# A change to a kernel

A Trainium2 kernel in raw Bass. Each change is traced through the code before it is run; then its result is given, and at the end why.

## The inputs

From the reference program:

~~~python
D_MODEL = 2048
BATCH = 1
SEQ = 256
DEPTH = 1
CHUNK = 64
N_MIXERS = 2
EPS = 1e-6
GLA_HEADS = 4
GLA_KEY_WIDTH = D_MODEL // 2
GLA_VAL_WIDTH = D_MODEL
GLA_DK = GLA_KEY_WIDTH // GLA_HEADS
GLA_DV = GLA_VAL_WIDTH // GLA_HEADS
GLA_GATE_RANK = 16
GLA_GATE_TEMP = 16.0
GLA_IN_WIDTH = 2 * GLA_KEY_WIDTH + 2 * GLA_VAL_WIDTH + GLA_GATE_RANK
S5_WIDTH = D_MODEL // 2
S5_GROUP = 16
S5_GROUPS = S5_WIDTH // S5_GROUP
S5_STATE = 64
S5_DT_MIN = 1e-3
S5_DT_MAX = 1e-1
S5_EIG_CLIP = -1e-4
MLP_HIDDEN = 4 * D_MODEL
N_HEADS = 8
HEAD_DIM = 128
ATTN_W = N_HEADS * HEAD_DIM
MOBA_BLOCK = 256
MOBA_TOPK = 3
MOBA_QCHUNK = 64
N_BUCKETS = 32
MAX_DISTANCE = 128
LRU_W = D_MODEL // 2
LRU_BLOCKS = 8
LRU_BW = LRU_W // LRU_BLOCKS
LRU_CONV = 4
LRU_C = 8.0
SC_W = D_MODEL // 2
SC_CONV = 3
D_FF = 4 * D_MODEL
N_BRANCH = 3
IN_SPLITS = (ATTN_W, ATTN_W, ATTN_W, LRU_W, LRU_W, SC_W, SC_W, SC_W, N_BRANCH * D_MODEL)
N_IN = sum(IN_SPLITS)
_drawn_inputs = setup_inputs
def setup_inputs(seed=0):
    out = dict(first_inputs(seed))
    for name, value in second_inputs(seed + 1).items():
        if name != "x":
            out[name + "_2"] = value
    return out
def setup_inputs(seed=0):
    import zlib
    import numpy as np
    out = dict(_drawn_inputs(seed))
    spreads = {}
    factors = {'gla_o_norm': 5.062,
     'mlp_norm': 2.989,
     'norm_mix_g_2': 2.793,
     'gate_b_2': 8.0,
     'rel_table_2': 6.578,
     'lru_ba_2': 64.0,
     'lru_bx_2': 28.693,
     'norm_mlp_g_2': 11.793,
     'final_g_2': 7.798,
     'lru_conv_b_2': 7.747}
    for name, (base, spread) in spreads.items():
        noise = np.random.default_rng([zlib.crc32(name.encode()), seed]).standard_normal(out[name].shape)
        drawn = base * np.exp(spread * noise) if base else spread * noise
        out[name] = __import__('jax').numpy.asarray(drawn.astype(out[name].dtype))
    for name, factor in factors.items():
        out[name] = (out[name] * factor).astype(out[name].dtype)
    return out
~~~

## The kernel

This version passes the check below. Parts that the changes do not touch are left out, as marked.

~~~python
from contextlib import ExitStack, contextmanager
import numpy as np
import concourse.bass as bass
from concourse import mybir
F32 = mybir.dt.float32
F32R = mybir.dt.float32r
ALU = mybir.AluOpType
ACT = mybir.ActivationFunctionType
AX_X = mybir.AxisListType.X
P = 128
T = 256
TT = T // P
D = 2048
KT = D // P
NB = 256
UK = 4
SLOTS = 4
PAIRS = KT // 2
EPS = 1e-6
HEADS, DK, DV, CHUNK = 4, 256, 512, 64
NCH = T // CHUNK
KEYW, VALW, RANK, TEMP = 1024, 2048, 16, 16.0
HID = 4 * D
NCK = HID // D
AH, AD = 8, 128
NBUCKET, MAXDIST = 32, 128
LW, CONV, SCONV = 1024, 4, 3
LKT = LW // P
NEG = -1e30
BW = 3 * P
STREAM = [("gk", 4, 4), ("gv", 8, 4), ("gq", 4, 4), ("gr", 8, 4), ("go", 8, 4), ("m1", 64, 4),
          ("q", 4, 4), ("k", 4, 4), ("v", 4, 4), ("xr", 4, 4), ("scc", 4, 4), ("scx", 4, 4),
          ("br", 4, 4), ("scb", 4, 4), ("mix", 48, 3), ("lo", 8, 4), ("m2", 64, 4)]
BLOCK0, ROUND0 = {}, {}
_b = _u = 0
# ... lines 36 to 39 left out
ROUNDS = _u // SLOTS
MIX_UNITS = (4, 2, 4, 2, 4, 2)
# ... lines 42 to 45 left out
ROWS = {}
# ... lines 47 to 52 left out
ROWS_A = _r
# ... lines 54 to 58 left out
ROWS_B = _r - P
CHUNK_PAIRS = [(0, 1), (0, 2), (0, 3), (1, 2), (1, 3), (2, 3)]
class Steps:
    def __init__(self, eng, sem):
        self.eng, self.sem, self.n, self.count = eng, sem, 0, 0
    def done(self, ins):
        ins.then_inc(self.sem, 1)
        self.n, self.count = self.n + 1, self.count + 1
        self.eng.wait_ge(self.sem, self.n)
    @contextmanager
    def loop(self, lo, hi, per):
        start, count = self.n, self.count
        with self.eng.Fori(lo, hi) as i:
            self.n = start + (i - lo) * per
            yield i
            assert self.count - count == per, (self.count - count, per)
        self.n, self.count = start + (hi - lo) * per, count + (hi - lo) * per
def bucket_rows():
    dist = (T - 1) - np.arange(BW)
    n = np.maximum(dist, 0)
    exact = NBUCKET // 2
    nf = np.maximum(n, 1).astype(np.float32)
    large = exact + (np.log(nf / np.float32(exact)) / np.float32(np.log(MAXDIST / exact))
                     * np.float32(NBUCKET - exact)).astype(np.int32)
    b = np.where(n < exact, n, np.minimum(large, NBUCKET - 1))
    b = np.where(dist < 0, NBUCKET, b)
    return (np.arange(NBUCKET + 1)[:, None] == b[None, :]).astype(np.float32)
def build(nc, a, out, scratch):
    ctx = ExitStack()
    top = [4352]
    def at(name, shape, dt=F32, offset=None):
        size = -(-int(np.prod(shape[1:])) * 4 // 32) * 32
        if offset is None:
            offset = top[0]
            top[0] += size
        return nc.alloc_sbuf_tensor_at(name, shape, dt, offset=offset)
    KB = 1024
    raw = at("raw", [P, SLOTS, UK, NB])
# ... lines 97 to 100 left out
    xres = at("xres", [P, KT, T])
    arena_z = top[0]
    mixs = at("mixs", [P, KT, 2, T], F32R)
    arena_g = top[0]
    ycs = at("ycs", [P, LKT, 2, T], F32R)
    lat = at("lat", [P, LKT, T])
    arena_m = top[0]
    mn = at("mn", [P, LKT, T])
    xtok = at("xtok", [P, TT, D], offset=arena_z)
    vtok = at("vtok", [P, TT, VALW], offset=arena_z)
    kT = at("kT", [P, 8, T], offset=arena_z + 16 * KB)
    qT = at("qT", [P, 8, T], offset=arena_z + 24 * KB)
    osb = at("osb", [P, KT, T], offset=arena_g)
    bias_rows = at("bias_rows", [P, AH, BW], offset=arena_h)
    wgs = at("wgs", [P, KT, 2, P], F32R, offset=arena_h + 12 * KB)
    keys_dec = at("keys_dec", [P, 2, 2, 6, CHUNK], offset=arena_h + 12 * KB)
    scores_sb = at("scores_sb", [P, 2, 2, T], offset=arena_h + 18 * KB)
    osq = at("osq", [P, 4, T], offset=arena_h + 22 * KB)
    wg_raw = at("wg_raw", [P, KT, RANK], offset=arena_h + 28 * KB)
    q2 = at("q2", [P, AH, T], offset=arena_z)
    k2 = at("k2", [P, AH, T], offset=arena_z + 8 * KB)
    v2 = at("v2", [P, TT, AH * AD], offset=arena_z + 16 * KB)
    skew = at("skew", [P, AH, T], offset=arena_z + 24 * KB)
    xc, cc = lat, mn
    attn = at("attn", [P, BW], offset=arena_g)
    attnT = at("attnT", [P, BW], offset=arena_g + 3 * KB // 2)
    gate_a = at("gate_a", [P, 2, T], offset=arena_g + 3 * KB)
    gate_x = at("gate_x", [P, 2, T], offset=arena_g + 5 * KB)
    lru_t = at("lru_t", [P, 2, T], offset=arena_g + 7 * KB)
    lru_a = at("lru_a", [P, 2, T], offset=arena_g + 9 * KB)
    lru_u = at("lru_u", [P, 2, T], offset=arena_g + 11 * KB)
    wax = at("wax", [P, 2, LKT, P], offset=arena_h + 16 * KB)
    ytok = at("ytok", [P, TT, D], offset=arena_z)
    corr = at("corr", [P, 2, 2, T])
    z = at("z", [P, 2, T])
    h = at("h", [P, 2, T])
    fo = at("fo", [P, 2, T])
    xpad = at("xpad", [P, 2, T + CONV - 1])
    sq = at("sq", [P, 2, 2, T])
    ssq = at("ssq", [P, 2, 2, T])
    rstd = at("rstd", [P, T])
    rres = at("rres", [P, T])
    rtmp = at("rtmp", [P, T])
    rcol = at("rcol", [P, TT])
    par = at("par", [P, 2 * P])
    stage = at("stage", [P, 2, P], offset=arena_g + 13 * KB)
    ident = at("ident", [P, P])
    ones = at("ones", [P, P])
    cst = at("cst", [P, 2])
    gmix = at("gmix", [P, KT])
    c8 = at("c8", [P, LKT])
    lam_t = at("lam_t", [P, 3, LKT])
    segm = at("segm", [P, LKT, T], offset=arena_g)
    dec = at("dec", [P, 6, LKT])
    btot = at("btot", [P, NCH, LKT])
    glow = at("glow", [RANK, T], offset=arena_g + 12 * KB)
    wgu = at("wgu", [RANK, KEYW], offset=arena_g + 8 * KB)
    onehot = at("onehot", [NBUCKET + 1, BW], offset=arena_h + 30 * KB)
    table = at("table", [NBUCKET + 1, AH])
    tbc = at("tbc", [NBUCKET + 1, AH, P], offset=arena_h + 24 * KB)
    amax = at("amax", [P, 2])
    asum = at("asum", [P, 2])
    ainv = at("ainv", [P, 2])
    assert top[0] <= 229344, top[0]
    def psum(name, shape):
        return ctx.enter_context(nc.psum_tensor(name, shape, F32))
    acc = psum("acc", [P, 2, 2, 2, T])
    flat = [psum(f"misc{i}", [P, 2 * T]) for i in range(4)]
    M = [m[:].rearrange("p (a b) -> p a b", a=2) for m in flat]
    def sem(name):
        return ctx.enter_context(nc.semaphore(name))
    raw_landed = [sem(f"raw_landed{i}") for i in range(SLOTS)]
    hi_done, lo_done, unit_used = sem("hi_done"), sem("lo_done"), sem("unit_used")
    corr_ready, main_read = sem("corr_ready"), sem("main_read")
    value_ready, hi_ready, split_done = sem("value_ready"), sem("hi_ready"), sem("split_done")
    f_in, f_out = sem("f_in"), sem("f_out")
    sq_ready, ssq_done, norm_mm = sem("sq_ready"), sem("ssq_done"), sem("norm_mm")
    std_done, rstd_done, ssq_clear = sem("std_done"), sem("rstd_done"), sem("ssq_clear")
    x_landed = [sem(f"x_landed{q}") for q in range(4)]
    par_landed, wg_landed, tab_landed = sem("par_landed"), sem("wg_landed"), sem("tab_landed")
    const_done, zero_done, table_ready = sem("const_done"), sem("zero_done"), sem("table_ready")
    gain_landed, par_mm, par_done, x_mm = sem("gain_landed"), sem("par_mm"), sem("par_done"), sem("x_mm")
    bias_mm, bias_copied, bias_out, skew_landed = (sem("bias_mm"), sem("bias_copied"),
                                                   sem("bias_out"), sem("skew_landed"))
    bias_free = sem("bias_free")
    wg_hi, wg_ready, glow_mm, glow_corr, glow_done = (sem("wg_hi"), sem("wg_ready"), sem("glow_mm"),
                                                      sem("glow_corr"), sem("glow_done"))
    gate_mm, gate_abs, gate_min, gate_ln = (sem("gate_mm"), sem("gate_abs"), sem("gate_min"),
                                            sem("gate_ln"))
    rcol_mm, rcol_done = sem("rcol_mm"), sem("rcol_done")
    suffix_done, suffix_exp, dec_diff, dec_done = (sem("suffix_done"), sem("suffix_exp"),
                                                   sem("dec_diff"), sem("dec_done"))
    kd_ready, sc_mm, sc_copied, o_mm, o_copied = (sem("kd_ready"), sem("sc_mm"), sem("sc_copied"),
                                                  sem("o_mm"), sem("o_copied"))
    osum_done, onorm_mm, ostd_done = sem("osum_done"), sem("onorm_mm"), sem("ostd_done")
    qk_mm, attn_max, attn_exp, attn_ready = (sem("qk_mm"), sem("attn_max"), sem("attn_exp"),
                                             sem("attn_ready"))
    at_mm, at_copied, pv_mm, ya_hi, ya_done = (sem("at_mm"), sem("at_copied"), sem("pv_mm"),
                                               sem("ya_hi"), sem("ya_done"))
    qkv_ready, xc_ready, wax_landed = sem("qkv_ready"), sem("xc_ready"), sem("wax_landed")
    ga_mm, gx_mm, ga_act, gx_act = sem("ga_mm"), sem("gx_mm"), sem("ga_act"), sem("gx_act")
    lru_v, lru_s, lru_done, lam_in, lam_out = (sem("lru_v"), sem("lru_s"), sem("lru_done"),
                                               sem("lam_in"), sem("lam_out"))
    y_mm, y_copied, y_scaled, out_done = sem("y_mm"), sem("y_copied"), sem("y_scaled"), sem("out_done")
    act_steps, dve_steps, pool_steps = sem("act_steps"), sem("dve_steps"), sem("pool_steps")
    def prm(name, j=0, n=1):
        r = ROWS[name][0] + j
        return par[:, bass.ds(r, n)] if not isinstance(r, int) else par[:, r:r + n]
    def bc(ap, n=2):
        return ap[:].unsqueeze(1).to_broadcast([P, n, T])
    def kt_of(t, k):
        return t[:, k] if isinstance(k, int) else t[:, bass.ds(k, 1)].squeeze(1)
    def pair(t, i):
        return t[:, bass.ds(2 * i, 2)] if not isinstance(i, int) else t[:, 2 * i:2 * i + 2]
    LAST = BLOCK0["m2"] + 63
    def mlp_walk(loop, name, up, down):
        b0, r0 = BLOCK0[name], ROUND0[name]
        def go(fn, c, p, **kw):
            half = 0 if fn is up else 8
            for g in range(2):
                i = 2 * p + g
                fn(c, i, b0 + 16 * c + half + i, r0 + 16 * c + half + i, g, **kw)
        go(up, 0, 0, first=True)
        with loop(1, 4, "up") as p:
            go(up, 0, p)
        with loop(0, 4, "down") as p:
            go(down, 0, p)
        with loop(1, NCK - 1, "chunk") as c:
            with loop(0, 4, "up") as p:
                go(up, c, p)
            with loop(0, 4, "down") as p:
                go(down, c, p)
        with loop(0, 4, "up") as p:
            go(up, NCK - 1, p)
        go(down, NCK - 1, 0, last=True)
        with loop(1, 3, "last") as p:
            go(down, NCK - 1, p, last=True)
        go(down, NCK - 1, 3, last=True)
    def straight_walk(names, fn):
        for name in names:
            n = next(k for s, k, _ in STREAM if s == name)
            for i in range(n):
                fn(name, i, BLOCK0[name] + i, ROUND0[name] + i, i % 2)
    def mix_walk(loop, fn):
        b0, r0 = BLOCK0["mix"], ROUND0["mix"]
        with loop(1, 5, "mix") as m:
            u = 0
            for s in range(2):
                for j, units in enumerate(MIX_UNITS):
                    g = (6 * s + j) % 2
                    fn(j, 2 * m + (s - 2), b0 + 12 * m + (6 * s + j - 12), r0 - 9 + 9 * m, u, units, g)
                    u += units
    def units_of(round_, first, n):
        return [(round_ + (first + k) // SLOTS, (first + k) % SLOTS) for k in range(n)]
    GLA_A = ["gk", "gv", "gq", "gr"]
    L2_A = ["q", "k", "v", "xr", "scc", "scx", "br", "scb"]
    w_cols = {"gk": ("gla_w_in", KEYW), "gv": ("gla_w_in", 2 * KEYW), "gq": ("gla_w_in", 0),
              "gr": ("gla_w_in", 2 * KEYW + VALW), "go": ("gla_w_out", 0),
              "q": ("w_in_2", 0), "k": ("w_in_2", 1024), "v": ("w_in_2", 2048),
              "xr": ("w_in_2", 3072), "br": ("w_in_2", 4096), "scb": ("w_in_2", 5120),
              "scc": ("w_in_2", 6144), "scx": ("w_in_2", 7168), "lo": ("w_out_2", 0)}
    block = ctx.enter_context(nc.Block())
    @block.sync
    def _(sp):
        def load(w, row, col, rnd, slot, free=False):
            src = w[bass.ds(row, UK * P), bass.ds(col, NB)].rearrange("(t p) n -> p t n", p=P)
            if not free and not (isinstance(rnd, int) and rnd == 0):
                sp.wait_ge(lo_done, SLOTS * (rnd - 1) + slot + 1)
            sp.dma_start(raw[:, slot], src).then_inc(raw_landed[slot], 16)
        def loop(lo, hi, _):
            return sp.Fori(lo, hi)
        def block_load(w, col, rnd):
            for u in range(4):
                load(w, UK * P * u, col, rnd, u)
# ... lines 275 to 280 left out
        sp.dma_start(wgu[:], a["gla_w_gate_up"]).then_inc(wg_landed, 16)
        for name, (r, k) in list(ROWS.items())[1:]:
            sp.dma_start(stage[r % P:r % P + k, r // P], a[name].rearrange("(r p) -> r p", p=P)).then_inc(par_landed, 16)
        def straight(name, i, b, rnd, g):
            if (name, i) == ("gk", 0):
                return
            w, col = w_cols[name]
            block_load(a[w], col + i * NB, rnd)
        straight_walk(GLA_A + ["go"], straight)
        def up(c, i, b, rnd, g, first=False):
            block_load(w_up[0], c * D + i * NB, rnd)
        def down(c, i, b, rnd, g, last=False):
            for u in range(4):
                load(w_up[1], c * D + UK * P * u, i * NB, rnd, u)
        w_up = (a["mlp_w_up"], a["mlp_w_down"])
        mlp_walk(loop, "m1", up, down)
        sp.wait_ge(bias_out, 16)
        sp.wait_ge(o_mm, HEADS)
        for hd in range(AH):
            src = scratch[hd * P * BW + P - 1:hd * P * BW + P - 1 + P * (BW - 1)]
            sp.dma_start(skew[:, hd], src.rearrange("(p n) -> p n", n=BW - 1)[:, 0:T]).then_inc(skew_landed, 16)
        def straight2(name, i, b, rnd, g):
            w, col = w_cols[name]
            block_load(a[w], col + i * NB, rnd)
            if (name, i) == ("k", 0):
                sp.wait_ge(unit_used, SLOTS * ROUND0["q"])
                for k, g in enumerate(("lru_wa_2", "lru_wx_2")):
                    sp.dma_start(wax[:, k], a[g].rearrange("g p n -> p g n")).then_inc(wax_landed, 16)
        straight_walk(L2_A, straight2)
        def mix(j, n, b, rnd, first, units, g):
            slots = units_of(rnd, first, units)
            if j % 2 == 0:
                for k, (r, s) in enumerate(slots):
                    load(a["w_in_2"], UK * P * k, 8192 + (j // 2) * D + n * NB, r, s)
            else:
                w = a[("w_attn_o_2", "w_lru_o_2", "w_sc_o_2")[j // 2]]
                load(w, UK * P, n * NB, *slots[1])
                load(w, 0, n * NB, *slots[0], free=True)
        mix_walk(loop, mix)
        straight_walk(["lo"], straight2)
        w_up = (a["w_mlp_up_2"], a["w_mlp_down_2"])
        mlp_walk(loop, "m2", up, down)
        for j in range(TT):
            for half in range(2):
                sp.wait_ge(y_scaled, 2 * j + half + 1)
                sp.dma_start(out[j * P:(j + 1) * P, half * 1024:half * 1024 + 1024],
                             ytok[:, j, half * 1024:half * 1024 + 1024]).then_inc(out_done, 16)
        sp.wait_ge(out_done, 64)
    @block.gpsimd
    def _(pool):
        own = Steps(pool, pool_steps)
        own.done(pool.memset(ident[:], 0.0))
        pool.affine_select(out=ident[:], in_=ident[:], compare_op=ALU.not_equal, fill=1.0, base=0,
                           pattern=[[-1, P]], channel_multiplier=1).then_inc(const_done, 1)
        pool.memset(ones[:], 1.0).then_inc(const_done, 1)
        pool.memset(cst[:, 0:1], EPS).then_inc(const_done, 1)
        pool.memset(cst[:, 1:2], 1.0).then_inc(const_done, 1)
        for norm in range(5):
            two = norm == 2
            if norm:
                pool.wait_ge(norm_mm, norm)
            own.done(pool.memset(ssq[:], 0.0))
            with pool.Fori(0, PAIRS) as i:
                pool.wait_ge(sq_ready, 8 * norm + i + 1)
                if norm:
                    pool.wait_ge(ssq_done, 8 * norm + i)
                else:
                    pool.wait_ge(ssq_done, i)
                for k in range(1 + two):
                    ins = pool.tensor_tensor(ssq[:, k], ssq[:, k], sq[:, k], ALU.add)
                ins.then_inc(ssq_done, 1)
            if norm == 0:
                pool.memset(wgs[:].bitcast(F32), 0.0).then_inc(zero_done, 1)
                own.done(pool.memset(table[:], NEG))
                pool.memset(xpad[:], 0.0).then_inc(zero_done, 1)
                own.done(pool.memset(segm[:], 1.0))
                first = segm[:].rearrange("p k (c s) -> p k c s", s=CHUNK)[:, :, :, 0:1]
                pool.memset(first, 0.0).then_inc(zero_done, 1)
                pool.wait_ge(zero_done, 3)
                pool.wait_ge(glow_mm, 1)
                pool.memset(scores_sb[CHUNK:P, :, 0, 0:CHUNK], 0.0)
                pool.memset(scores_sb[CHUNK:P, :, 1, P:P + CHUNK], 0.0).then_inc(zero_done, 1)
                pool.wait_ge(zero_done, 4)
    @block.tensor
    def _(pe):
        def loop(lo, hi, _):
            return pe.Fori(lo, hi)
        def gemm(b, units, g, x, ready, k0=0, tokens_out=False, mid=None, before=None, mid_unit=2):
            if not (isinstance(b, int) and b < 2):
                pe.wait_ge(main_read, b - 1)
            for u, (rnd, slot) in enumerate(units):
                if before:
                    before(u)
                pe.wait_ge(lo_done, SLOTS * rnd + slot + 1)
                for s, v in ready(u):
                    pe.wait_ge(s, v)
                for t in range(UK):
                    k = UK * u + t
                    start, stop = k == 0, (u == len(units) - 1 and t == UK - 1)
                    for j in range(2):
                        cols = slice(j * P, j * P + P)
                        if tokens_out:
                            pe.matmul(acc[:, g, j], x[:, k0 + k, 0, cols], wsp[:, slot, t], start=start,
                                      stop=False, skip_group_check=True)
                            ins = pe.matmul(acc[:, g, j, 1], x[:, k0 + k, 1, cols], wsp[:, slot, t, 0],
                                            start=False, stop=stop, skip_group_check=True)
                        else:
                            pe.matmul(acc[:, g, j], wsp[:, slot, t, 0, cols], x[:, k0 + k], start=start,
                                      stop=False, skip_group_check=True)
                            ins = pe.matmul(acc[:, g, j, 1], wsp[:, slot, t, 1, cols], x[:, k0 + k, 0],
                                            start=False, stop=stop, skip_group_check=True)
                ins.then_inc(unit_used, 1)
                if mid and u == mid_unit:
                    mid()
        def norm(n, two=False):
            def run():
                pe.wait_ge(ssq_done, 8 * (n + 1))
                for s, v in {0: [], 1: [(ostd_done, HEADS)], 2: [(std_done, 2)], 3: [(gx_act, 4)]}[n]:
                    pe.wait_ge(s, v)
                for k in range(1 + two):
                    for j in range(2):
                        ins = pe.matmul(M[0][:, k], ones[:], ssq[:, k, j], start=(j == 0), stop=(j == 1),
                                        skip_group_check=True)
                ins.then_inc(norm_mm, 1)
            return run
        def split_upto(base):
            return lambda u: [(split_done, base + 2 * (u + 1))]
        pe.wait_ge(const_done, 2)
        pe.wait_ge(gain_landed, 16)
        pe.transpose(M[3][:, 0, 0:KT], stage[0:KT, 0], ident[0:KT, 0:KT]).then_inc(par_mm, 1)
        def inputs(u):
            for i in ((0, 1, 2, 3, 4), (5, 6), (7,), ())[u]:
                if i % 2 == 0:
                    pe.wait_ge(x_landed[i // 2], 16)
                if i >= 3:
                    pe.wait_ge(value_ready, i - 2)
                for t in range(2):
                    for j in range(TT):
                        k = 2 * i + t
                        ins = pe.transpose(M[i % 3][:, t, j * P:(j + 1) * P], xtok[:, j, k * P:(k + 1) * P], ident[:])
                ins.then_inc(x_mm, 1)
            if u == 3:
                pe.wait_ge(par_landed, 16 * (len(ROWS) - 1))
                pe.wait_ge(par_done, 1)
                pe.transpose(M[3][:, 0, 0:ROWS_A], stage[0:ROWS_A, 0], ident[0:ROWS_A, 0:ROWS_A])
                pe.transpose(M[3][:, 1, 0:ROWS_B], stage[0:ROWS_B, 1], ident[0:ROWS_B, 0:ROWS_B]).then_inc(par_mm, 1)
        def hooks(name, i):
            if name == "gv":
                pe.wait_ge(table_ready, 1)
                if i:
                    pe.wait_ge(bias_copied, i)
                else:
                    pe.wait_ge(gate_min, 2)
                    pe.wait_ge(gate_abs, 2)
                pe.matmul(flat[3][:, 0:BW], tbc[:, i], onehot[:], start=True, stop=True).then_inc(bias_mm, 1)
            if (name, i) == ("gk", 1):
                pe.wait_ge(wg_ready, 1)
                pe.wait_ge(std_done, 1)
                for k in range(KT):
                    pe.matmul(M[1], wgs[:, k, 0], xs[:, k], start=(k == 0), stop=False, skip_group_check=True)
                    ins = pe.matmul(M[1][:, 1], wgs[:, k, 1], xs[:, k, 0], start=False, stop=(k == KT - 1),
                                    skip_group_check=True)
                ins.then_inc(glow_mm, 1)
                pe.wait_ge(rstd_done, 1)
                for j in range(TT):
                    ins = pe.transpose(M[2][:, j, 0:P], rstd[:, j * P:(j + 1) * P], ident[:])
                ins.then_inc(rcol_mm, 1)
            if name == "gk" and i in (2, 3):
                pe.wait_ge(glow_done, 1)
                pe.wait_ge(rcol_done, 1)
                pe.wait_ge(par_done, 2)
                if i == 3:
                    pe.wait_ge(gate_min, 1)
                    pe.wait_ge(gate_abs, 1)
                for f in range(4):
                    ft = 4 * (i - 2) + f
                    ins = pe.matmul(M[2 + f // 2][:, f % 2], wgu[:, ft * P:(ft + 1) * P], glow[:],
                                    start=True, stop=True, skip_group_check=True)
                ins.then_inc(gate_mm, 1)
            step = {"gq": i, "gr": 4 + i}.get(name, 99)
            if 1 <= step <= 4:
# ... lines 462 to 465 left out
                for cs in range(NCH):
                    rows = slice((cs % 2) * CHUNK, (cs % 2) * CHUNK + CHUNK)
                    for ct in range(cs, NCH):
                        for dt in range(2):
# ... lines 470 to 473 left out
                            ins = pe.matmul(M[1][rows, cs // 2, ct * CHUNK:(ct + 1) * CHUNK], keys,
                                            qT[:, 2 * hd + dt, ct * CHUNK:(ct + 1) * CHUNK],
                                            start=(dt == 0), stop=(dt == 1), skip_group_check=True)
                ins.then_inc(sc_mm, 1)
            if 2 <= step <= 5:
# ... lines 479 to 485 left out
                for dv in range(4):
                    vals = slice(hd * DV + dv * P, hd * DV + (dv + 1) * P)
                    pe.matmul(M[2 + dv // 2][:, dv % 2], vtok[:, 0, vals], scores_sb[:, hd % 2, 0], start=True,
                              stop=False, skip_group_check=True)
                    ins = pe.matmul(M[2 + dv // 2][:, dv % 2, P:T], vtok[:, 1, vals], scores_sb[:, hd % 2, 1, P:T],
                                    start=False, stop=True, skip_group_check=True)
                ins.then_inc(o_mm, 1)
            if 3 <= step <= 6:
# ... lines 494 to 497 left out
                for j in range(2):
                    ins = pe.matmul(M[0][:, 0], ones[:], osq[:, j], start=(j == 0), stop=(j == 1),
                                    skip_group_check=True)
                ins.then_inc(onorm_mm, 1)
        def straight(name, i, b, rnd, g):
            mid, before = (norm(0), inputs) if (name, i) == ("gk", 0) else (None, None)
            gemm(b, units_of(rnd, 0, 4), g, xs, split_upto(PAIR0["x1"]), tokens_out=(name == "gv"), mid=mid,
                 before=before, mid_unit=3)
            hooks(name, i)
        straight_walk(GLA_A, straight)
        def out_proj(name, x, base):
            r0, b0 = ROUND0[name], BLOCK0[name]
            with pe.Fori(0, 4) as p:
                for g in range(2):
                    gemm(b0 + 2 * p + g, units_of(r0 + 2 * p + g, 0, 4), g, x, split_upto(base))
        out_proj("go", hs, PAIR0["gr"])
        def mlp(name, x_base, h_base, norm_no, final):
            def up(c, i, b, rnd, g, first=False):
                gemm(b, units_of(rnd, 0, 4), g, xs, split_upto(x_base),
                     mid=norm(norm_no) if first and g == 0 else None)
            def down(c, i, b, rnd, g, last=False):
                gemm(b, units_of(rnd, 0, 4), g, hs, split_upto(h_base + 8 * c))
                if last and final:
                    y_transpose(i)
            mlp_walk(loop, name, up, down)
        def y_transpose(i):
            if isinstance(i, int) and i == 0:
                return
            pe.wait_ge(value_ready, FINAL0 + i)
            if not (isinstance(i, int) and i == 1):
                pe.wait_ge(y_copied, i - 1)
            for t in range(2):
                for j in range(TT):
                    ins = pe.transpose(M[1][:, j, t * P:(t + 1) * P], h[:, t, j * P:(j + 1) * P], ident[:])
            ins.then_inc(y_mm, 1)
        mlp("m1", PAIR0["xm1"], PAIR0["h1"], 1, False)
        def hooks2(name, i):
            if (name, i) == ("k", 0):
# ... lines 536 to 540 left out
            if name not in order:
                return
            s = order[name] + i
            if s < AH:
                pe.wait_ge(qkv_ready, 12)
                if s:
                    pe.wait_ge(attn_max, s)
                pe.matmul(flat[1][:, 0:P], q2[:, s, 0:P], k2[:, s, 0:P], start=True, stop=True, skip_group_check=True)
                pe.matmul(flat[1][:, P:BW], q2[:, s, P:T], k2[:, s, :], start=True, stop=True,
                          skip_group_check=True).then_inc(qk_mm, 1)
            if 1 <= s <= AH:
                pe.wait_ge(attn_ready, s)
# ... lines 553 to 557 left out
            if 2 <= s <= AH + 1:
                hd = s - 2
                pe.wait_ge(at_copied, hd + 1)
                if hd:
                    pe.wait_ge(ya_done, hd)
                pe.matmul(M[3][:, 0], v2[:, 0, hd * AD:(hd + 1) * AD], attnT[:, 0:T], start=True, stop=False,
                          skip_group_check=True)
                pe.matmul(M[3][:, 0, P:T], v2[:, 1, hd * AD:(hd + 1) * AD], attnT[:, T:BW], start=False,
                          stop=True, skip_group_check=True).then_inc(pv_mm, 1)
            if 4 <= s < 12:
                li, kind = (s - 4) // 2, (s - 4) % 2
# ... lines 569 to 574 left out
                for j in range(2):
                    ins = pe.matmul(M[0][:, j], wax[:, kind, 2 * li + j], xc[:, 2 * li + j], start=True, stop=True,
                                    skip_group_check=True)
                ins.then_inc(gx_mm if kind else ga_mm, 1)
        def straight2(name, i, b, rnd, g):
            mid = norm(2, two=True) if (name, i) == ("q", 0) else None
            gemm(b, units_of(rnd, 0, 4), g, xs, split_upto(PAIR0["x2"]), tokens_out=(name == "v"), mid=mid)
            hooks2(name, i)
        straight_walk(L2_A, straight2)
        def mix(j, n, b, rnd, first, units, g):
            if j % 2 == 0:
                gemm(b, units_of(rnd, first, units), g, xs, lambda u: [])
            else:
                x, k0 = ((hs, 0), (hs, LKT), (ycs, 0))[j // 2]
                gemm(b, units_of(rnd, first, units), g, x,
                     lambda u: [(split_done, PAIR0["mix"])] + ([(ya_done, AH)] if j == 1 else []), k0=k0)
        mix_walk(loop, mix)
        out_proj("lo", mixs, PAIR0["mix"])
        mlp("m2", PAIR0["xm2"], PAIR0["h2"], 3, True)
        y_transpose(PAIRS)
        pe.wait_ge(ssq_done, 40)
        for j in range(TT):
            for k in range(2):
                ins = pe.matmul(M[0][:, 0, 2 * j:2 * j + 2], ssq[:, 0, k, j * P:(j + 1) * P], ones[:, 0:2], start=(k == 0),
                                stop=(k == 1), skip_group_check=True)
        ins.then_inc(norm_mm, 1)
    def look_ahead(rnd, first, n):
        return units_of(rnd + 1, first, n)
    def is_past_end(rnd):
        return isinstance(rnd, int) and rnd >= ROUNDS
    @block.scalar
    def _(act):
        own = Steps(act, act_steps)
        PER = {"up": 0, "down": 0, "chunk": 0, "last": 0, "mix": 0}
        def loop(lo, hi, kind):
            return own.loop(lo, hi, PER[kind])
        def split_hi(rnd, slot):
            if is_past_end(rnd):
                return
            act.wait_ge(raw_landed[slot], 16 * (rnd + 1))
            if not (isinstance(rnd, int) and rnd == 0):
                act.wait_ge(unit_used, SLOTS * (rnd - 1) + slot + 1)
            act.activation(wsp[:, slot, :, 0], raw[:, slot], ACT.Copy).then_inc(hi_done, 1)
        def evac(b, rnd, first, n, g):
            ahead = look_ahead(rnd, first, n)
            for r, s in ahead[:-1]:
                split_hi(r, s)
            r, s = units_of(rnd, first, n)[-1]
            act.wait_ge(unit_used, SLOTS * r + s + 1)
            act.activation(corr[:, g], acc[:, g, :, 1], ACT.Copy).then_inc(corr_ready, 1)
            split_hi(*ahead[-1])
        def emit(pair_no, dst, i, src=h):
            act.wait_ge(value_ready, pair_no + 1)
            act.activation(pair(dst, i)[:, :, 0], src[:], ACT.Copy).then_inc(hi_ready, 1)
        def squares(n, i, gain=None):
            if not (n == 0 and isinstance(i, int) and i == 0):
                act.wait_ge(ssq_done, 8 * n + i)
            ins = act.activation(sq[:, 0], pair(xres, i), ACT.Square)
            if gain:
                for j in range(2):
                    ins = act.activation(sq[:, 1, j], kt_of(xres, 2 * i + j), ACT.Square, scale=prm(gain, 2 * i + j))
            ins.then_inc(sq_ready, 1)
        def function(no, func, biases=None):
            act.wait_ge(f_in, no + 1)
            if biases is None:
                act.activation(fo[:], z[:], func).then_inc(f_out, 1)
            else:
                for j in range(2):
                    ins = act.activation(fo[:, j], z[:, j], func, bias=biases[j])
                ins.then_inc(f_out, 1)
        def std(n):
            act.wait_ge(norm_mm, n + 1)
            act.activation(rtmp[:], M[0][:, 0], ACT.Sqrt, scale=1.0 / D, bias=cst[:, 0:1]).then_inc(std_done, 1)
            if n == 2:
                act.wait_ge(rstd_done, 3)
                act.activation(rtmp[:], rstd[:], ACT.Sqrt, scale=1.0 / D, bias=cst[:, 0:1]).then_inc(std_done, 1)
# ... lines 651 to 715 left out
        def gla(name, i, b, rnd, g):
            evac(b, rnd, 0, 4, g)
            if (name, i) == ("gk", 0):
                std(0)
            if name == "gr":
                function(FUN0["gr"] + i, ACT.Sigmoid)
                if i == 0:
                    act.wait_ge(bias_out, 16)
                emit(PAIR0["gr"] + i, hs, i)
            gla_hooks(name, i)
        straight_walk(GLA_A, gla)
        def out_proj(name, pairs0, norm_no):
            with own.loop(0, 4, 0) as p:
                for g in range(2):
                    i = 2 * p + g
                    evac(BLOCK0[name] + i, ROUND0[name] + i, 0, 4, g)
                    emit(pairs0 + i, xs, i)
                    squares(norm_no, i)
        out_proj("go", PAIR0["xm1"], 1)
        def mlp(name, h_base, norm_no, then):
            def up(c, i, b, rnd, g, first=False):
                evac(b, rnd, 0, 4, g)
                if first and g == 0:
                    std(norm_no)
                emit(h_base + 8 * c + i, hs, i, src=z)
            def down(c, i, b, rnd, g, last=False):
                evac(b, rnd, 0, 4, g)
                if last:
                    then(i)
            mlp_walk(loop, name, up, down)
        def to_second(i):
            emit(PAIR0["x2"] + i, xs, i)
            squares(2, i, gain="final_norm")
        mlp("m1", PAIR0["h1"], 1, to_second)
        def l2_hooks(name, i):
            order = {"xr": 0, "scc": 4, "scx": 8, "br": 12}
            if name not in order:
                return
            s = order[name] + i
            if s < AH:
# ... lines 756 to 793 left out
        def second(name, i, b, rnd, g):
            evac(b, rnd, 0, 4, g)
            if (name, i) == ("q", 0):
                std(2)
            if name == "br":
                function(FUN0["br"] + i, ACT.Gelu_apprx_tanh)
                emit(PAIR0["yb"] + i, hs, 4 + i)
            if name == "scb":
                emit(PAIR0["yc"] + i, ycs, i)
            l2_hooks(name, i)
        straight_walk(L2_A, second)
        def mix(j, n, b, rnd, first, units, g):
            evac(b, rnd, first, units, g)
            if j % 2 == 0:
                function(FUN0["gate"] + 3 * n + j // 2, ACT.Sigmoid,
                         [prm("gate_b_2", (j // 2) * KT + 2 * n + k) for k in range(2)])
            if j == 5:
                emit(PAIR0["mix"] + n, mixs, n)
        mix_walk(loop, mix)
        out_proj("lo", PAIR0["xm2"], 3)
        def y_copy(i):
            if isinstance(i, int) and i == 0:
                return
            act.wait_ge(y_mm, i)
            act.activation(ytok[:, :, bass.ds(NB * (i - 1), NB)], M[1], ACT.Copy).then_inc(y_copied, 1)
        def to_output(i):
            act.wait_ge(value_ready, FINAL0 + i + 1)
            squares(4, i)
            y_copy(i)
        mlp("m2", PAIR0["h2"], 3, to_output)
        y_copy(PAIRS)
        act.wait_ge(norm_mm, 5)
        act.activation(rcol[:], M[0][:, 0, 0:4:2], ACT.Sqrt, scale=1.0 / D, bias=cst[:, 0:1]).then_inc(std_done, 1)
    @block.vector
    def _(dve):
        own = Steps(dve, dve_steps)
        UP, DOWN, LASTD, MIX = 2, 2, 2, 8
        PER = {"up": UP, "down": DOWN, "chunk": 4 * UP + 4 * DOWN, "last": LASTD, "mix": MIX}
        def loop(lo, hi, kind):
            return own.loop(lo, hi, PER[kind])
        def split_lo(rnd, slot):
            if is_past_end(rnd):
                return
            dve.wait_ge(hi_done, SLOTS * rnd + slot + 1)
            dve.tensor_tensor(wsp[:, slot, :, 1], raw[:, slot], wsp[:, slot, :, 0].bitcast(F32),
                              ALU.subtract).then_inc(lo_done, 1)
        def take(b, rnd, first, n, g):
            for r, s in look_ahead(rnd, first, n)[:-1]:
                split_lo(r, s)
            dve.wait_ge(corr_ready, b + 1)
            dve.tensor_tensor(z[:], acc[:, g, :, 0], corr[:, g], ALU.add).then_inc(main_read, 1)
            dve.wait_ge(main_read, b + 1)
        def last_split(rnd, first, n):
            split_lo(*look_ahead(rnd, first, n)[-1])
        def emit(pair_no, dst, i, src=h):
            dve.wait_ge(hi_ready, pair_no + 1)
            dve.tensor_tensor(pair(dst, i)[:, :, 1], src[:], pair(dst, i)[:, :, 0].bitcast(F32),
                              ALU.subtract).then_inc(split_done, 1)
            dve.wait_ge(split_done, pair_no + 1)
        def gained(i, gain):
            for j in range(2):
                g = gmix[:, bass.ds(2 * i + j, 1)] if gain == "gmix" else prm(gain, 2 * i + j)
                ins = dve.tensor_scalar(h[:, j], kt_of(xres, 2 * i + j), g, None, ALU.mult)
            ins.then_inc(value_ready, 1)
        def scaled(dst, factor=1.0):
            return dve.scalar_tensor_tensor(out=dst, in0=z[:], scalar=factor, in1=bc(rstd), op0=ALU.mult, op1=ALU.mult)
        dve.wait_ge(par_mm, 1)
        dve.tensor_copy(par[:, 0:KT], M[3][:, 0, 0:KT]).then_inc(par_done, 1)
        dve.wait_ge(par_done, 1)
        for i in range(PAIRS + 1):
            if i < PAIRS:
                dve.wait_ge(x_mm, i + 1)
                dve.tensor_copy(xres[:, 2 * i:2 * i + 2], M[i % 3])
                for j in range(2):
                    ins = dve.tensor_scalar((h, fo)[i % 2][:, j], M[i % 3][:, j], prm("gla_norm", 2 * i + j), None, ALU.mult)
                ins.then_inc(value_ready, 1)
            if i:
                emit(PAIR0["x1"] + i - 1, xs, i - 1, src=(h, fo)[(i - 1) % 2])
            if i and i % 2 == 0:
                split_lo(0, i // 2 - 1)
        def parameters():
            dve.wait_ge(par_mm, 2)
            dve.tensor_copy(par[:, KT:ROWS_A], M[3][:, 0, KT:ROWS_A])
            dve.tensor_copy(par[:, P:P + ROWS_B], M[3][:, 1, 0:ROWS_B]).then_inc(par_done, 1)
            dve.wait_ge(par_done, 2)
            dve.tensor_tensor(gmix[:], prm("final_norm", 0, KT), prm("norm_mix_g_2", 0, KT), ALU.mult)
            own.done(dve.tensor_scalar(lam_t[:, 2], prm("lru_lambda_2", 0, LKT), -1.0, 0.0, ALU.mult, ALU.max))
        def softplus():
            dve.wait_ge(lam_in, 1)
            e, s1, s2 = lam_t[:, 1], lam_t[:, 0], c8[:]
            own.done(dve.tensor_scalar(s1, e, 2.0, None, ALU.add))
            own.done(dve.reciprocal(s1, s1))
            own.done(dve.tensor_tensor(s1, s1, e, ALU.mult))
            own.done(dve.tensor_tensor(s2, s1, s1, ALU.mult))
            own.done(dve.tensor_scalar(e, s2, 1.0 / 15, 1.0 / 13, ALU.mult, ALU.add))
            for k in (11, 9, 7, 5, 3, 1):
                own.done(dve.tensor_tensor(e, e, s2, ALU.mult))
                own.done(dve.tensor_scalar(e, e, 1.0 / k, None, ALU.add))
            own.done(dve.tensor_tensor(e, e, s1, ALU.mult))
            own.done(dve.scalar_tensor_tensor(out=e, in0=e, scalar=2.0, in1=lam_t[:, 2], op0=ALU.mult, op1=ALU.add))
            dve.tensor_scalar(c8[:], e, -8.0, None, ALU.mult).then_inc(lam_out, 1)
        def gla_hooks(name, i):
            if (name, i) == ("gv", 5):
                softplus()
            if (name, i) == ("gk", 0):
                parameters()
                dve.wait_ge(wg_hi, 1)
                dve.tensor_tensor(wgs[:, :, 1, 0:RANK], wg_raw[:], wgs[:, :, 0, 0:RANK].bitcast(F32),
                                  ALU.subtract).then_inc(wg_ready, 1)
            if (name, i) == ("gk", 1):
                dve.wait_ge(glow_corr, 1)
                own.done(dve.tensor_tensor(glow[:], M[1][0:RANK, 0], fo[0:RANK, 0], ALU.add))
                dve.tensor_tensor(glow[:], glow[:], rstd[0:RANK], ALU.mult).then_inc(glow_done, 1)
                dve.wait_ge(rcol_mm, 1)
                dve.tensor_copy(rcol[:], M[2][:, :, 0]).then_inc(rcol_done, 1)
                dve.wait_ge(tab_landed, 32)
                dve.wait_ge(glow_mm, 1)
                for hd in range(AH):
                    ins = dve.tensor_copy(tbc[:, hd], table[:, hd:hd + 1].to_broadcast([NBUCKET + 1, P]))
                ins.then_inc(table_ready, 1)
            if name == "gk" and i in (2, 3):
# ... lines 915 to 926 left out
            if (name, i) == ("gv", 3):
                by = [t[:].rearrange("p k (c s) -> p (k c) s", s=CHUNK) for t in (lat, mn)]
                n = LKT * NCH
                dve.tensor_tensor(by[0], by[1][:, :, CHUNK - 1:CHUNK].to_broadcast([P, n, CHUNK]), by[1],
                                  ALU.subtract).then_inc(suffix_done, 1)
                own.done(dve.tensor_copy(btot[:, 0], mn[:, :, CHUNK - 1]))
# ... lines 933 to 959 left out
        def inv_rms(std_no):
            dve.wait_ge(std_done, std_no)
            dve.reciprocal(rstd[:], rtmp[:]).then_inc(rstd_done, 1)
            dve.wait_ge(rstd_done, std_no)
# ... lines 964 to 990 left out
        def add_residual(i):
            own.done(dve.tensor_tensor(pair(xres, i), pair(xres, i), z[:], ALU.add))
        def out_proj(name, pairs0, gain):
            with own.loop(0, 4, 2) as p:
                for g in range(2):
                    i = 2 * p + g
                    take(BLOCK0[name] + i, ROUND0[name] + i, 0, 4, g)
                    add_residual(i)
                    gained(i, gain)
                    last_split(ROUND0[name] + i, 0, 4)
                    emit(pairs0 + i, xs, i)
        out_proj("go", PAIR0["xm1"], "mlp_norm")
        def mlp(name, h_base, std_no, gain, pairs0):
            def up(c, i, b, rnd, g, first=False):
                take(b, rnd, 0, 4, g)
                if first and g == 0:
                    inv_rms(std_no)
                own.done(scaled(h[:]))
                dve.scalar_tensor_tensor(out=z[:], in0=h[:], scalar=0.0, in1=h[:], op0=ALU.max,
                                         op1=ALU.mult).then_inc(value_ready, 1)
                last_split(rnd, 0, 4)
                emit(h_base + 8 * c + i, hs, i, src=z)
            def down(c, i, b, rnd, g, last=False):
                take(b, rnd, 0, 4, g)
                add_residual(i)
                if last:
                    if pairs0 == FINAL0 and not (isinstance(i, int) and i == 0):
                        dve.wait_ge(y_mm, i)
                    gained(i, gain)
                last_split(rnd, 0, 4)
                if last and pairs0 != FINAL0:
                    emit(pairs0 + i, xs, i)
            mlp_walk(loop, name, up, down)
        mlp("m1", PAIR0["h1"], 2, "gmix", PAIR0["x2"])
        def l2_hooks(name, i):
# ... lines 1026 to 1031 left out
            if name not in order:
                return
            s = order[name] + i
            if s < AH:
# ... lines 1036 to 1070 left out
        def conv(dst, j, width, weight, shift, bias=None):
            for k in range(width):
# ... lines 1073 to 1082 left out
                if k < width - 1:
                    own.done(ins)
            return ins
        def second(name, i, b, rnd, g):
            take(b, rnd, 0, 4, g)
# ... lines 1088 to 1158 left out
        mix_walk(loop, mix)
        out_proj("lo", PAIR0["xm2"], "norm_mlp_g_2")
        mlp("m2", PAIR0["h2"], 5, "final_g_2", FINAL0)
        dve.wait_ge(std_done, 6)
        own.done(dve.reciprocal(rcol[:], rcol[:]))
        dve.wait_ge(y_copied, PAIRS)
        for j in range(TT):
            for half in range(2):
                part = ytok[:, j, half * 1024:half * 1024 + 1024]
                dve.tensor_scalar(part, part, rcol[:, j:j + 1], None, ALU.mult).then_inc(y_scaled, 1)
    return ctx
NAMES = ["x", "gla_norm", "gla_w_in", "gla_w_gate_up", "gla_b_gate", "gla_o_norm", "gla_w_out", "mlp_norm",
         "mlp_w_up", "mlp_w_down", "final_norm", "norm_mix_g_2", "w_in_2", "gate_b_2", "rel_table_2", "w_attn_o_2",
         "lru_conv_w_2", "lru_conv_b_2", "lru_wa_2", "lru_ba_2", "lru_wx_2", "lru_bx_2", "lru_lambda_2", "w_lru_o_2",
         "sc_conv_w_2", "w_sc_o_2", "w_out_2", "norm_mlp_g_2", "w_mlp_up_2", "w_mlp_down_2", "final_g_2"]
def kernel(**inputs):
    import concourse.bacc as bacc
    from concourse.bass_utils import run_bass_kernel_spmd
    nc = bacc.Bacc("TRN2", target_bir_lowering=False, num_devices=1,
                   dynamic_dma_scratch_size=4096)
    arrays, aps = {}, {}
# ... lines 1180 to 1189 left out
    for name, v in arrays.items():
        aps[name[3:]] = nc.dram_tensor(name, v.shape, mybir.dt.from_np(v.dtype), kind="ExternalInput").ap()
    out = nc.dram_tensor("out_dram", (T, D), F32, kind="ExternalOutput").ap()
    scratch = nc.dram_tensor("bias_scratch", (AH * P * BW,), F32, kind="Internal").ap()
    with build(nc, aps, out, scratch):
        pass
    r = run_bass_kernel_spmd(nc, [arrays], core_ids=[0])
    return r.results[0]["out_dram"].reshape(1, T, D)
~~~

## The check

Each version is built for the chip and then run in the instruction-level simulator with its race detector on. The run must end, and the outputs must be finite and agree with the reference within bounds. A version can fail by a data race, a semaphore race, a deadlock, NaN or inf, wrong values, a read of memory that it has not written, or a refusal by the build. The simulator fills memory that was never written with NaN and refuses most reads of bytes that still belong to an earlier tile.

## Change 1, to the kernel above

~~~diff
--- before.py
+++ after.py
@@ -162,6 +162,8 @@
     asum = at("asum", [P, 2])
     ainv = at("ainv", [P, 2])
     assert top[0] <= 229344, top[0]
+    warm = at("warm", [P, 4096], F32R, offset=arena_z + 16 * KB)
+    warm_far = at("warm_far", [P, P], F32R, offset=arena_m)
     def psum(name, shape):
         return ctx.enter_context(nc.psum_tensor(name, shape, F32))
     acc = psum("acc", [P, 2, 2, 2, T])
@@ -202,6 +204,7 @@
     lru_v, lru_s, lru_done, lam_in, lam_out = (sem("lru_v"), sem("lru_s"), sem("lru_done"),
                                                sem("lam_in"), sem("lam_out"))
     y_mm, y_copied, y_scaled, out_done = sem("y_mm"), sem("y_copied"), sem("y_scaled"), sem("out_done")
+    warm_lower, warm_upper = sem("warm_lower"), sem("warm_upper")
     act_steps, dve_steps, pool_steps = sem("act_steps"), sem("dve_steps"), sem("pool_steps")
     def prm(name, j=0, n=1):
         r = ROWS[name][0] + j
@@ -329,6 +332,8 @@
     @block.gpsimd
     def _(pool):
         own = Steps(pool, pool_steps)
+        pool.memset(warm[:, 0:2048].bitcast(F32), 0.0).then_inc(warm_lower, 1)
+        pool.wait_ge(warm_lower, 1)
         own.done(pool.memset(ident[:], 0.0))
         pool.affine_select(out=ident[:], in_=ident[:], compare_op=ALU.not_equal, fill=1.0, base=0,
                            pattern=[[-1, P]], channel_multiplier=1).then_inc(const_done, 1)
@@ -405,6 +410,29 @@
             return run
         def split_upto(base):
             return lambda u: [(split_done, base + 2 * (u + 1))]
+        pe.wait_ge(warm_lower, 1)
+        pe.wait_ge(warm_upper, 1)
+        def apart(lo, n, size, odd):
+            return warm[:, lo:lo + 2 * n].rearrange("p (g h s) -> p g h s", h=2, s=size)[:, :, odd]
+        def warm_up(weights, moving, n=512, m=P, backwards=False):
+            for i in range(8):
+                to = acc[0:m, 1, i % 2].rearrange("p a b -> p (a b)")[:, 0:n]
+                if backwards:
+                    to = to[:, ::-1]
+                pe.matmul(to, weights, moving, start=(i < 2), stop=(i > 5), skip_group_check=True)
+        plain, wide = warm[:, 0:P], warm[:, 1024:1536]
+        warm_up(plain, wide)
+        warm_up(plain, wide)
+        warm_up(plain, warm[:, 1024:1280], n=256)
+        warm_up(plain, wide[:, ::-1], backwards=True)
+        for size in (4, 8, 16, 32, 64, 128):
+            warm_up(plain, apart(1024, 512, size, 0))
+        warm_up(warm[:, 0:2 * P:2], wide)
+        warm_up(warm[:, 0:4 * P:4], wide)
+        warm_up(warm_far[:], wide)
+        warm_up(warm[:, 0:64], wide, m=64)
+        warm_up(plain, warm[:, 1024:2048:2])
+        warm_up(plain, warm[:, 1024:1028].unsqueeze(1).to_broadcast([P, P, 4]))
         pe.wait_ge(const_done, 2)
         pe.wait_ge(gain_landed, 16)
         pe.transpose(M[3][:, 0, 0:KT], stage[0:KT, 0], ident[0:KT, 0:KT]).then_inc(par_mm, 1)
@@ -857,6 +885,8 @@
             ins.then_inc(value_ready, 1)
         def scaled(dst, factor=1.0):
             return dve.scalar_tensor_tensor(out=dst, in0=z[:], scalar=factor, in1=bc(rstd), op0=ALU.mult, op1=ALU.mult)
+        dve.memset(warm_far[:].bitcast(F32), 0.0)
+        dve.memset(warm[:, 2048:4096].bitcast(F32), 0.0).then_inc(warm_upper, 1)
         dve.wait_ge(par_mm, 1)
         dve.tensor_copy(par[:, 0:KT], M[3][:, 0, 0:KT]).then_inc(par_done, 1)
         dve.wait_ge(par_done, 1)
~~~

### Trace

1. The diff, hunk by hunk.
 - Two SBUF names with fixed offsets: `warm` [128, 4096] F32R at `arena_z + 16 * KB`, and `warm_far` [128, 128] F32R at `arena_m`.
 - Two semaphores, `warm_lower` and `warm_upper`.
 - gpsimd: a zero memset of `warm[:, 0:2048]`, an increment and a wait, ahead of `ident`.
 - tensor: two waits, then 16 calls of `warm_up`, each with 8 matmuls into `acc[0:m, 1, i % 2]`.
 - vector: memsets of `warm_far` and `warm[:, 2048:4096]`, ahead of the first `par_mm` wait.

2. Space. `warm` takes 4096 * 4 = 16384 bytes, from arena_z+16K to arena_z+32K. `mixs` is 16 * 2 * 256 * 4 = 32 KiB and sets `arena_g` = arena_z+32K, so `warm` ends exactly there. `warm_far` is 512 bytes. `ycs` is 16 KiB and `lat` 8 KiB, so `arena_m` = arena_g+24K, the start of `mn`. Both names pass an explicit offset, so `top[0]` does not grow.

3. Is either region live when the memsets run?
 - `xtok` is 2 * 2048 * 4 = 16 KiB at arena_z and ends where `warm` starts.
 - The early tenants of the G arena are `segm` (0 to 8K), `wgu` (8K to 12K), `glow` (12K to 13K) and `stage` (13K to 14K). All end before arena_g+24K.
 - `wgs`, `wg_raw` and `onehot` are offset from `arena_h`, whose line is left out. It is defined among the lines before `xres`; `arena_z` is taken after `xres`. Their printed extents are at most 31.5 KiB, the same span as an `hs`-sized tile, so nothing printed puts them in Z or M.

4. Who reuses these bytes later? `kT` and `qT` occupy arena_z+16K to +32K, and `mn` starts at `arena_m`. Their first writers are in left-out lines. A key or query projection result needs `corr_ready`, which follows `unit_used`, incremented by a PE matmul after the whole warm-up in PE program order. The Trainium skill (TensorE) states that matmuls start and complete in program order, so that increment covers the earlier reads of `warm`. Gate data that ends in `mn` follows `gate_mm`, which is later still on PE. Write-after-write against the memsets is covered as well: PE waits for both semaphores before any of those increments.

5. Does PE read bytes nobody wrote? The plain weights are columns 0:128. `0:2 * P:2` reaches 254, `0:4 * P:4` reaches 508, and `0:64` is inside. The moving operands are 1024:1536, 1024:1280, 1024:2048 with step 2, and 1024:1028 broadcast. `apart(1024, 512, size, 0)` starts from 1024:2048. All lie inside columns 0:2048, which the Pool memset writes before `warm_lower` reaches 1. Columns 2048:4096 are never read by the warm-up.

6. `warm_far` has no increment of its own. The Vector queue is strict FIFO, and the following memset carries `warm_upper`. Could PE see `warm_upper` = 1 before `warm_far` is written? The skill warns that the pipeline flush is not a visibility fence for an immediate reader. Here the increment comes with the second memset's completion, behind the first in the queue. Printed code uses the same form: `tensor_copy(xres...)` has no increment and is followed by ops whose last one carries `value_ready`. The second write's completion therefore stands for the first.

7. Shapes, by hand.
 - `acc[0:m, 1, j]` is [m, 2, 256], flattened to [m, 512]: one 2 KiB bank.
 - `apart` with size 4 gives g = 1024 / 8 = 128, so [128, 128, 4] = 512 elements. Size 32 gives g = 16, also 512. Size 128 gives g = 4, also 512.
 - The broadcast is [128, 128, 4] = 512 elements, and the n=256 case is 256 against 256.
 - The m=64 case has 64 weight columns and 64 output partitions from 0.
 Element counts agree everywhere. Some moving operands are 3-D against a 2-D output; whether the builder compares ranks is not shown.

8. Operand legality. F32R meets F32R on both sides, the output is fp32 in PSUM, and the addresses are 4-byte aligned. The F32 bitcast memset of an F32R tile matches the printed `wgs` memset. Less usual are step -1 on both moving operand and output, weight steps 2 and 4, and 64 weight columns in F32R. Is any of these refused? `wgs` is padded from 16 to 128 columns, which hints that narrow F32R weights might be unwelcome. Against that, the skill's PSUM measurements describe float32r matmuls as forcing col_grp=0xf, with clearing that follows the written quadrants. Its cacheline note makes non-contiguous PSUM patterns slow, not illegal. The Trainium skill does not say that any of these forms is forbidden for float32r. This stays the weakest place.

9. PSUM state. For each call, i=0 starts bank (1,0) and i=1 starts bank (1,1); i=2 to 5 accumulate, and i=6 and i=7 stop. Each bank gets exactly one start and one stop. The n=256 and m=64 calls clear before use, and their accumulating matmuls touch the same elements. All products are 0 * 0, so no NaN arises.

10. Does residue reach the real GEMM? Block 0 uses g=0. Block 1 uses g=1, and its first matmul into each j is `acc[:, g, j]` with `start = k == 0` over the full bank of 512 columns, on all 128 partitions. That clears the bits and overwrites. ScalarE and VectorE first read `acc[:, 1]` for b=1, after the last `unit_used` of that block and `corr_ready` = 2. Nothing else touches those two banks earlier, so there is no bank conflict.

11. Waits. Pool increments `warm_lower` once and waits for 1 before the `ident` memset. Vector increments `warm_upper` once, ahead of its wait on `par_mm`. PE waits for both before its first transpose. Neither producer depends on PE, so no cycle forms. Each semaphore has one increment and no clear. `Steps` counts are untouched because neither memset goes through `own.done`, and both are outside loops.

12. Neighbours. Pool's delayed `ident` still precedes `const_done`, and PE still waits for `const_done` >= 2 before the `stage` transpose. The Vector memsets precede a wait and share no bytes with `par`. The sync queue's first loads need no PE progress while their slots are free, and later loads wait on `lo_done`, which merely arrives later.

13. Weighing. The riskiest access for data is the reuse of the G=1 banks, closed by `start, stop = k == 0, ...` on block 1. The riskiest SBUF reuse is `kT`/`qT` over `warm`, closed by the in-order PE increments. What remains is a possible refusal of an unusual F32R pattern (reversed output, stepped or 64-column weights), for which no stated rule exists but for which the padding of `wgs` is a faint warning. The forecast is a pass, with a build refusal as the main alternative.

Verdict before the run: it passes the check (chance of passing: 62 in 100).

### Result

The version passed the check. It also gave the right result on a Trainium2 chip.

## Why change 1 passed

A near version failed with a semaphore race:

~~~text
SemaphoreRace: Pool (I-2230) waits for semaphore $187 warm_set >= 1, which can be met by Pool (I-2228) (incremented it to 1) and also by DVE (I-14457) (incremented it to 2): on hardware the wait may pass after either.
~~~

From that version to this one:

~~~diff
--- before.py
+++ after.py
@@ -205,5 +205,5 @@
                                                sem("lam_in"), sem("lam_out"))
     y_mm, y_copied, y_scaled, out_done = sem("y_mm"), sem("y_copied"), sem("y_scaled"), sem("out_done")
-    warm_set = sem("warm_set")
+    warm_lower, warm_upper = sem("warm_lower"), sem("warm_upper")
     act_steps, dve_steps, pool_steps = sem("act_steps"), sem("dve_steps"), sem("pool_steps")
     def prm(name, j=0, n=1):
@@ -333,6 +333,6 @@
     def _(pool):
         own = Steps(pool, pool_steps)
-        pool.memset(warm[:, 0:2048].bitcast(F32), 0.0).then_inc(warm_set, 1)
-        pool.wait_ge(warm_set, 1)
+        pool.memset(warm[:, 0:2048].bitcast(F32), 0.0).then_inc(warm_lower, 1)
+        pool.wait_ge(warm_lower, 1)
         own.done(pool.memset(ident[:], 0.0))
         pool.affine_select(out=ident[:], in_=ident[:], compare_op=ALU.not_equal, fill=1.0, base=0,
@@ -411,5 +411,6 @@
         def split_upto(base):
             return lambda u: [(split_done, base + 2 * (u + 1))]
-        pe.wait_ge(warm_set, 2)
+        pe.wait_ge(warm_lower, 1)
+        pe.wait_ge(warm_upper, 1)
         def apart(lo, n, size, odd):
             return warm[:, lo:lo + 2 * n].rearrange("p (g h s) -> p g h s", h=2, s=size)[:, :, odd]
@@ -886,5 +887,5 @@
             return dve.scalar_tensor_tensor(out=dst, in0=z[:], scalar=factor, in1=bc(rstd), op0=ALU.mult, op1=ALU.mult)
         dve.memset(warm_far[:].bitcast(F32), 0.0)
-        dve.memset(warm[:, 2048:4096].bitcast(F32), 0.0).then_inc(warm_set, 1)
+        dve.memset(warm[:, 2048:4096].bitcast(F32), 0.0).then_inc(warm_upper, 1)
         dve.wait_ge(par_mm, 1)
         dve.tensor_copy(par[:, 0:KT], M[3][:, 0, 0:KT]).then_inc(par_done, 1)
~~~

The easiest place to break was the start handshake. Two engines zero `warm`: Pool with `pool.memset(warm[:, 0:2048].bitcast(F32), 0.0)`, Vector with `dve.memset(warm[:, 2048:4096].bitcast(F32), 0.0)`. Pool also waits on its own memset.

In the near version both incremented `warm_set`. Pool's `pool.wait_ge(warm_set, 1)` was meant for its own memset (I-2228), but the message says DVE's I-14457 can meet it too: nothing orders the two increments. PE's wait for 2 needed both increments, and the message does not name it.

This version gives each producer its own semaphore. `pool.wait_ge(warm_lower, 1)` can be met only by Pool's memset, and PE takes `pe.wait_ge(warm_lower, 1)` and `pe.wait_ge(warm_upper, 1)`. The deciding rule comes from the message: a wait must not be satisfiable by different unordered increments.

Stale data is closed separately. Every warm-up read of `warm` stays in columns 0:2048, behind `warm_lower`; `warm_far` precedes the Vector memset that carries `warm_upper`. Block 1 starts both g=1 banks again with `start, stop = k == 0, ...` over all 512 columns. The build accepted the reversed, stepped and 64-column operands, and the chip run gave the right result.

The trace in hindsight. The forecast was right. Step 11 decided it: "Each semaphore has one increment and no clear", though it did not raise the shared-counter hazard that the near version shows.

The result settles the doubt of step 8 about unusual F32R patterns and of step 7 about ranks. Steps 3 and 4 rested partly on left-out lines: the place of `arena_h`, and the first writers of `kT`, `qT` and `mn`.

To carry over. When two engines each initialise part of a buffer and one of them also waits on its own part, check that each increment a wait on the counter does not count is ordered after that wait or after the increments it counts; separate semaphores remove the question here.
